# A change to a kernel

A Trainium2 kernel in raw Bass. Each change is traced through the code before it is run; then its result is given, and at the end why.

## The inputs

From the reference program:

~~~python
D_MODEL = 1024
BATCH = 1
SEQ = 256
DEPTH = 1
FOURIER_GROUPS = 4
FOURIER_GROUP_DIM = 128
D_FOURIER = FOURIER_GROUPS * FOURIER_GROUP_DIM
D_CONV = D_MODEL
CONV_WIDTH = 3
N_BRANCHES = 2
D_IN_PROJ = D_FOURIER + 3 * D_CONV + N_BRANCHES * D_MODEL
N_EXPERTS = 16
EC_CAPACITY = 2
D_EXPERT = 2048
N_MOD = 6
RMS_EPS = 1e-6
HEAD_DIM = 64
NSA_HEADS = 8
NSA_KV_GROUPS = 2
NSA_HPG = NSA_HEADS // NSA_KV_GROUPS
NSA_WIDTH = NSA_HEADS * HEAD_DIM
NSA_KV_WIDTH = NSA_KV_GROUPS * HEAD_DIM
CMP_LEN = 32
CMP_STRIDE = 16
CMP_HIDDEN = 2 * HEAD_DIM
SLC_BLOCK = 64
SLC_TOPN = 16
WINDOW = 512
MOBA_HEADS = 8
MOBA_WIDTH = MOBA_HEADS * HEAD_DIM
MOBA_BLOCK = 256
MOBA_TOPK = 3
TOTAL_HEADS = NSA_HEADS + MOBA_HEADS
Q_CHUNK = 32
COL_WIDTHS = (NSA_WIDTH, 6 * NSA_KV_WIDTH, 3 * NSA_HEADS, NSA_WIDTH, 3 * MOBA_WIDTH, MOBA_WIDTH, 2 * D_MODEL)
IN_COLS = NSA_WIDTH + 6 * NSA_KV_WIDTH + 3 * NSA_HEADS + NSA_WIDTH + 3 * MOBA_WIDTH + MOBA_WIDTH + 2 * D_MODEL
DEPTH_3 = 2
def setup_inputs(seed=0):
    out = dict(first_inputs(seed))
    for name, value in second_inputs(seed + 1).items():
        if name != "x":
            out[name + "_2"] = value
    for name, value in third_inputs(seed + 2).items():
        if name != "x":
            out[name + "_3"] = value
    return out
def setup_inputs(seed=0):
    import zlib
    import numpy as np
    out = dict(_drawn_inputs(seed))
    spreads = {}
    factors = {'g_norm_mix': 3.807,
     'b_gate': 8.0,
     'g_norm_moe': 5.534,
     'b_router': 8.0,
     'cmp_pe_k_2': 8.0,
     'na_rpb_3': 6.211,
     'diff_lambda_3': 6.296,
     'diff_subln_3': 2.78,
     'mla_q_norm_3': 8.0,
     'mla_kv_norm_3': 8.0}
    for name, (base, spread) in spreads.items():
        noise = np.random.default_rng([zlib.crc32(name.encode()), seed]).standard_normal(out[name].shape)
        drawn = base * np.exp(spread * noise) if base else spread * noise
        out[name] = __import__('jax').numpy.asarray(drawn.astype(out[name].dtype))
    for name, factor in factors.items():
        out[name] = (out[name] * factor).astype(out[name].dtype)
    return out
~~~

## The kernel

This version passes the check below. Parts that the changes do not touch are left out, as marked.

~~~python
import math
from contextlib import ExitStack
import numpy as np
import concourse.bass as bass
from concourse import mybir
ALU = mybir.AluOpType
ACT = mybir.ActivationFunctionType
AX_X = mybir.AxisListType.X
F32 = mybir.dt.float32
F32R = mybir.dt.float32r
P = 128
T = 256
TT = T // P
D = 1024
# ... lines 15 to 25 left out
HD = 64
NCMP = (T - 32) // 16 + 1
DFF = ((8 * D + 3 * 256 - 1) // (3 * 256)) * 256
FT = DFF // P
LAYERS = 2
# ... lines 31 to 61 left out
    half = 16
# ... lines 63 to 72 left out
    mult = sum(((np.abs(rel) <= w // 2) & (rel % d == 0)).astype(np.int64) for w, d in NDIL)
# ... lines 74 to 77 left out
    at, pos = {}, 0
    for n in names:
        at[n] = (pos, c[n].shape[1])
# ... lines 81 to 86 left out
    return kept, at, dft, np.concatenate([hot, add], axis=1).astype(np.float32)
def slope(i):
    return float(np.float32(2.0 ** (-8.0 * (i + 1) / NHEAD)))
def names(prefix, n):
    return [f"{prefix}{i}" for i in range(n)]
ADA_FIRST = (2, 3, 0, 1)
# ... lines 93 to 95 left out
def with_ada(pieces):
    out = []
    for n in pieces:
        out.append(n)
# ... lines 100 to 107 stand in the diff
          + names("qb", 2) + names("kb", 2) + names("vb", 2) + names("zb", 2)
          + names("mA", 4) + names("mB", 4) + names("yt", 4)
          + ["wa0", "wa1", "wb0", "wb1", "wa2", "wa3", "wb2", "wb3"] + names("wo2_", 4))
AT = {n: i for i, n in enumerate(PIECES)}
LP = (names("n4_", 4) + ["cq", "ckv", "qa0", "cqT", "ckvT", "ka0"] + names("uq", 2) + names("ukv", 2) + ["va0"]
# ... lines 113 to 115 left out
LAT = {n: i for i, n in enumerate(LP)}
# ... lines 117 to 195 left out
CH3 = [("cq", L3AT["win0"], KT, 416, 0, 256, 0, "cq"), ("ckvkr", L3AT["win0"], KT, 416, 256, 160, 0, "ckv")]
# ... lines 197 to 203 left out
C1AT, C2AT, C3AT = ({c[0]: i for i, c in enumerate(ch)} for ch in (CH1, CH2, CH3))
# ... lines 205 to 215 left out
    full = []
# ... lines 217 to 230 left out
def program(nc, a, cst_at, out):
    with ExitStack() as ctx:
        def sb(name, cols, parts=P):
            return ctx.enter_context(nc.sbuf_tensor(name, [parts, cols], F32))[:, :]
        def sem(name):
            return ctx.enter_context(nc.semaphore(name))
# ... lines 237 to 244 left out
        x_moe, xR = twice("xR", 2 * KT * T)
        xR = xR.rearrange("p (c k t) -> p c k t", c=2, k=KT)
        cst = sb("cst", a["c_kept"].shape[1])
        vec1 = sb("vec1", 112)
        vec2 = sb("vec2", 78)
        stat = sb("stat", 512)
        mt2 = sb("mt2", 2 * 512)
        arena, arena_r = twice("arena", ARENA)
        psum = ctx.enter_context(nc.psum_tensor("psum", [P, 8, 512], F32))[:, :, :]
# ... lines 254 to 256 left out
        def R(at, kt, c=2):
            return arena_r[:, at:at + c * kt * T].rearrange("p (c k t) -> p c k t", c=c, k=kt)
        ident, ones = K("ident"), K("ones")
# ... lines 260 to 269 left out
        uf = pl(TT * 512).rearrange("p (t n) -> p t n", t=TT)
        v_at = pl.at
        vT = pl(KT * T).rearrange("p (k t) -> p k t", k=KT)
        cv = pl(KT * (T + 2)).rearrange("p (k t) -> p k t", k=KT)
        b_at = pl.at
        bT = pl(KT * T).rearrange("p (k t) -> p k t", k=KT)
# ... lines 276 to 279 left out
        Bcs = gbT.rearrange("p (g h) t -> p g (h t)", g=4)
        fmR = R(pl.at, 4)
        pl(2 * 4 * T)
        dfts = pl(TT * 2 * T).rearrange("p (k n) -> p k n", k=TT)
        dftg = pl(2 * P).rearrange("p (c n) -> p c n", c=2)
# ... lines 285 to 291 left out
        top = Place(ARENA - KT * 32 - NE)
# ... lines 293 to 298 stand in the diff
        lamprod = early(LAYERS * 2 * 32).rearrange("p (l c n) -> p l c n", l=LAYERS, c=2)
        assert early.at <= ga_at + KT * T
        xn1 = vT.rearrange("p k t -> p (k t)").rearrange("p (t d) -> p t d", t=TT)
        mtmp = uf.rearrange("p t n -> p (t n)")
# ... lines 303 to 336 left out
        p2.at = 3 * D
# ... lines 338 to 372 left out
        p3.at = 3 * D
# ... lines 374 to 387 left out
        mix = p3(TT * D).rearrange("p (t d) -> p t d", t=TT)
# ... lines 389 to 395 left out
        p3.at = act_end
        t5b = p3(8 * TT * T).rearrange("p (h t n) -> p h t n", h=8, t=TT)
        pj.at = p3.at
# ... lines 399 to 404 stand in the diff
            assert _p[0] <= 512
            return stat[:, _p[0] - n:_p[0]]
        neghalf = small(2)
        mod = small(48)
        Am, Bm, Af = small(8), small(8), small(8)
        ssq, rstd = small(2), small(2)
# ... lines 411 to 436 left out
        c_low = [sem(f"c_low{i}") for i in range(3)]
        e_unit = sem("e_unit")
        w3_ready = [sem(f"w3_ready{i}") for i in range(RING)]
# ... lines 440 to 448 stand in the diff
        mod_mm = sem("mod_mm")
# ... lines 450 to 465 left out
        n3_rstd, n3_xn = sem("n3_rstd"), sem("n3_xn")
# ... lines 467 to 477 left out
        act_done = sem("act_done")
# ... lines 479 to 485 stand in the diff
        s_out = sem("s_out")
# ... lines 487 to 489 left out
        def chunk(blk, c):
            _, n, kt, width, c0, cols, at, _ = (CH1, CH2, CH3)[blk][c]
            lo = (n % RING) * SLOT + at
            w, low = (t[:, lo:lo + kt * width].rearrange("p (k c) -> p k c", k=kt)[:, :, c0:c0 + cols]
                      for t in (ring, ring_r))
            h0 = RING * SLOT + (c % 2) * 2048
            high = ring_r[:, h0:h0 + kt * cols].rearrange("p (k c) -> p k c", k=kt)
            return w, high, low
# ... lines 498 to 507 left out
        def piece(eng, i, l=None):
            if l is None:
                eng.wait_ge(g_ready, i + 1)
            else:
                eng.wait_ge(g3_ready, l * LPN + (i + 1))
        def bank_free(eng, i, l=None):
            if i >= 4:
                if l is None:
                    eng.wait_ge(g_free[i % 4], i // 4)
                else:
                    eng.wait_ge(g3_free[i % 4], l * BANK3[i % 4] + i // 4)
        def taken(eng, *idx, l=None):
            for i in sorted({i % 4: i for i in sorted(idx)}.values()):
                if l is None:
                    eng.wait_ge(g_free[i % 4], i // 4 + 1)
                else:
# ... lines 524 to 529 stand in the diff
        def piece_used(eng, blk, c, l=None):
            name = (CH1, CH2, CH3)[blk][c][7]
            if blk < 2:
                piece(eng, AT[name])
            elif name[:2] == "dn":
                eng.wait_ge(w3_dn, l * 10 + (int(name[2:]) + 1))
            else:
                piece(eng, LAT[name], l)
        class Splitter:
            def __init__(self, eng, blk, l=None):
                self.eng, self.blk, self.l, self.next = eng, blk, l, 0
            def ahead(self, c):
                n = len((CH1, CH2, CH3)[self.blk])
                while self.next <= min(c + 2, n - 1):
                    for i in range(2):
                        self.half(self.next, i)
            def half(self, c, i):
                self.split(c, i)
                self.next = c + i
        class High(Splitter):
            def split(self, c, i):
                blk, l = self.blk, self.l
                n = (CH1, CH2, CH3)[blk][c][1]
                if i == 0:
                    if blk == 0:
                        self.eng.wait_ge(w_ready[n % RING], landed(n))
                    elif blk == 1:
                        self.eng.wait_ge(w2_ready[n % RING], landed2(n))
                    else:
                        self.eng.wait_ge(w3_ready[n % RING], landed3(n, l))
                    if c >= 2:
                        piece_used(self.eng, blk, c - 2, l)
                w, high, _ = chunk(blk, c)
                k = halves(blk, c)[i]
                nc.scalar.copy(high[:, k, :], w[:, k, :]).then_inc(c_high[blk], 1)
        class Low(Splitter):
            def split(self, c, i):
                blk, l = self.blk, self.l
                w, high, low = chunk(blk, c)
                base = 0 if l is None else l * (2 * len(CH3))
                k = halves(blk, c)[i]
                self.eng.wait_ge(c_high[blk], base + (2 * c + i + 1))
                nc.vector.tensor_tensor(low[:, k, :], w[:, k, :], high[:, k, :].bitcast(F32),
                                        ALU.subtract).then_inc(c_low[blk], 1)
# ... lines 574 to 604 left out
        def _(sp):
            sp.dma_start(cst, a["c_kept"]).then_inc(in_cst, 16)
            def unit(n, *moves):
                if n >= RING:
                    sp.wait_ge(g_ready, LAST[n - RING] + 1)
                for dst, src in moves:
                    sp.dma_start(dst, src).then_inc(w_ready[n % RING], 16)
# ... lines 612 to 615 left out
            def ada(u):
# ... lines 617 to 621 left out
            for u in ADA_FIRST:
                ada(u)
                if u == ADA_FIRST[1]:
                    sp.dma_start(x, a["x"].rearrange("b (t p) d -> p (b t) d", p=P)).then_inc(in_x, 16)
# ... lines 626 to 635 stand in the diff
                                     a["w_router"].rearrange("l (j p c) e -> p (l j) c e", p=P, c=2)[:, :, c, :]).then_inc(in_moe, 16)
                    sp.dma_start(brow, a["b_router"].partition_broadcast(P).squeeze(1)).then_inc(in_moe, 16)
                    sp.dma_start(gbc, a["g_final"].unsqueeze(0).partition_broadcast(P).squeeze(1)).then_inc(in_moe, 16)
                if UNITS[UAT[f"win{i}"] + 1][:3] == "ada":
                    ada(int(UNITS[UAT[f"win{i}"] + 1][3:]))
# ... lines 641 to 765 left out
        def _(pool):
# ... lines 767 to 788 left out
            def entry_roots(n):
                for t in range(TT):
                    pool.wait_ge(x4_sq, n * 4 + 2 * (t + 1))
                    step(sum_and_eps(rstd[:, t:t + 1], ssq4[:, 2 * t:2 * t + 1], ssq4[:, 2 * t + 1:2 * t + 2]))
                    root(rstd[:, t:t + 1]).then_inc(n3_rstd, 1)
            pool.wait_ge(n_sq, TT)
            step(nc.gpsimd.tensor_scalar(rstd, ssq, EPS, None, ALU.add))
            pool.wait_ge(consts_set, 1)
            root(rstd).then_inc(n_rstd, 1)
# ... lines 798 to 803 left out
            pool.dma_start(na_row, narow[0:56, :]).then_inc(rel_na, 16)
# ... lines 805 to 810 stand in the diff
            pool.dma_start(t5_rep[:, 0:P * REL].rearrange("r (q n) -> r q n", q=P),
# ... lines 812 to 814 left out
            root_of_quarters().then_inc(n_rstd, 1)
            pool.wait_ge(n_rstd, 2)
            pool.wait_ge(mod_done, 4)
            for j in range(4):
                rows_ = slice(32 * j, 32 * j + 32)
# ... lines 820 to 883 left out
        def _(act):
            def square(junk, src, total):
                return nc.scalar.activation(junk, src, ACT.Square, scale=1.0 / math.sqrt(D), accum_out=total)
            def high_rows(first, A, l=None):
                for h in range(4):
                    i = first + h
                    piece(act, i, l)
                    for m in range(2):
                        k = 2 * h + m
                        o = nc.scalar.activation(xR[:, 0, k, :], G(i)[:, m * T:m * T + T], ACT.Copy, scale=A[:, k:k + 1])
                    o.then_inc(n_hi, 1)
# ... lines 895 to 918 left out
            def ada_part(u):
# ... lines 920 to 923 left out
                nc.scalar.copy(part[:, p % 2, :], G(i)).then_inc(g_free[i % 4], 1)
            act.wait_ge(v_cols, 1)
# ... lines 926 to 928 left out
            for t in range(TT):
                square(xn1[:, t, :], x[:, t, :], ssq[:, t:t + 1]).then_inc(n_sq, 1)
            act.wait_ge(lam_s, 1)
            nc.scalar.activation(lamexp, lamsum, ACT.Exp).then_inc(lam_e, 1)
# ... lines 933 to 956 stand in the diff
                high.ahead(C1AT[f"c{h}"])
                if f"c{h}" in ADA_AFTER:
                    ada_part(ADA_AFTER[f"c{h}"])
            for b, (nm, dstT) in enumerate((("ga", gaT), ("gb", gbT))):
                for h in range(4):
# ... lines 962 to 964 left out
                    for m in range(2):
                        k = 2 * h + m
                        o = nc.scalar.activation(dstT[:, k, :], G(i)[:, m * T:m * T + T], ACT.Sigmoid,
                                                 bias=vec1[:, 96 + 8 * b + k:97 + 8 * b + k])
                    o.then_inc(g_free[i % 4], 1)
# ... lines 970 to 995 left out
            for t in range(TT):
                o = nc.scalar.activation(xn2[:, t, :].rearrange("p (j c n) -> p j c n", j=4, c=2),
                                         x[:, t, :].rearrange("p (j n c) -> p j c n", j=4, c=2), ACT.Copy,
                                         scale=rstd[:, t:t + 1])
            o.then_inc(n_xn, 1)
            with act.Fori(0, NE) as e:
                act.wait_ge(e_gath, e + 1)
                nc.scalar.copy(xg, psum[:, 3, 0:T]).then_inc(e_xg, 1)
# ... lines 1004 to 1006 left out
                nc.scalar.copy(hT.rearrange("p s n -> p (s n)"), psum[:, 3, :]).then_inc(e_hT, 1)
# ... lines 1008 to 1010 left out
            for t in range(TT):
# ... lines 1012 to 1019 stand in the diff
                src = G(i) if src is None else src(G(i))
                free = g_free if l is None else g3_free
                return nc.scalar.activation(d, src, func, scale=scale).then_inc(free[i % 4], 1)
# ... lines 1023 to 1071 left out
            for kind, n, *rest in PLAN2:
# ... lines 1073 to 1097 left out
                elif n[:2] == "kb":
# ... lines 1099 to 1102 left out
                    o.then_inc(g_free[i % 4], 1)
# ... lines 1104 to 1114 left out
            high.ahead(C2AT["mB3"])
            for q in range(2):
                for nm in ("wa", "wb"):
# ... lines 1118 to 1129 stand in the diff
                    act.wait_ge(x4_done, n * 4 + (q + 1))
                    square(mix[:, t, c], x[:, t, c], ssq4[:, q:q + 1]).then_inc(x4_sq, 1)
            Q = {"qa0": (0, -SC), "qb0": (2, -((HD // 2) ** -0.5)), "qc0": (0, -SC)}
# ... lines 1133 to 1143 stand in the diff
                    if kind == "job":
# ... lines 1145 to 1204 left out
                for i in range(11):
                    high.ahead(C3AT[f"gu{2 * i}"])
                    if i >= 2:
                        taken(act, LAT[f"gu{2 * i - 3}"], l=l)
                    take(f"gu{2 * i}", silu[i % 2], ACT.Silu, l=l)
# ... lines 1210 to 1215 stand in the diff
            def mm(o, l, r, s=True, e=True):
                return nc.tensor.matmul(o, l, r, start=s, stop=e)
            def unit(n):
                pe.wait_ge(w_ready[n % RING], landed(n))
            def ready(o, l):
                return o.then_inc(g_ready if l is None else g3_ready, 1)
            def rows(i, w, kt, c0, width, xs, l=None):
                bank_free(pe, i, l)
                for t in range(TT):
                    for k in range(kt):
                        o = mm(G(i)[:, t * width:(t + 1) * width], xs[:, k, t * P:t * P + P], w[:, k, c0:c0 + width],
# ... lines 1227 to 1235 stand in the diff
                mm(o, lh, rl, False, False)
# ... lines 1237 to 1249 stand in the diff
            def rows3(i, blk, name, xs, l=None, c0=0, width=256, first=None, counted=None, r=0, count=1):
                wh, wl = opened(i, blk, name, l, r)
                kt = wh.shape[1]
# ... lines 1253 to 1258 stand in the diff
                                (wh[:, k, c0:c0 + width], wl[:, k, c0:c0 + width]), k == 0, k == kt - 1)
                return ready(o, l) if r == count - 1 else o
            def cols3(i, blk, name, xs, l=None, c0=0, ms=2, k0=0, first=None, r=0, count=1):
                wh, wl = opened(i, blk, name, l, r)
                kt = wh.shape[1]
# ... lines 1264 to 1273 stand in the diff
                    if normed is not None and h == 0:
                        pe.wait_ge(normed, at + (t + 1))
# ... lines 1276 to 1283 stand in the diff
            pe.wait_ge(in_cst, 16)
            nc.tensor.transpose(psum[:, 5, 0:112], vrow[0:112, 0, :], ident[0:112, 0:112])
            for c in range(2):
                nc.tensor.transpose(psum[:, 5, 256 + 12 * c:268 + 12 * c], vpair[0:12, c:2 * P:2], ident[0:12, 0:12])
            nc.tensor.transpose(psum[:, 5, 128:206], vrow[0:78, 1, :], ident[0:78, 0:78]).then_inc(v_used, 1)
            pe.wait_ge(in_rel, 48)
            mm(psum[0:8, 7, :], t5tab[0:32, :], t5hot[0:32, :]).then_inc(v_used, 1)
            pe.wait_ge(rel_src, 1)
            pe.wait_ge(c_act, 1)
            def mod_second(u):
# ... lines 1294 to 1302 left out
                else:
# ... lines 1304 to 1306 left out
                    mm(psum[:, 6 + r % 2, :], ones, part[:, ADA_AT[u] % 2, :]).then_inc(mod_mm, 1)
            def mod_first(u):
                i, n = AT[f"ada{u}"], UAT[f"ada{u}"]
                unit(n)
                bank_free(pe, i)
                w = slot(n).rearrange("p (k c) -> p k c", k=KT)
                for k in range(2):
                    for j in range(4):
# ... lines 1315 to 1320 stand in the diff
            mod_second(ADA_FIRST[-1])
# ... lines 1322 to 1356 stand in the diff
                cols3(AT[f"wf{h}"], 0, f"wf{h}", (fmR[:, 0], fmR[:, 1]))
# ... lines 1358 to 1360 left out
            def turn_piece(h):
# ... lines 1362 to 1368 left out
                o.then_inc(g_ready, 1)
# ... lines 1370 to 1571 left out
            for q in range(2):
                for b, nm in ((0, "wa"), (1, "wb")):
                    for h in (2 * q, 2 * q + 1):
                        cols3(AT[f"{nm}{h}"], 1, f"{nm}{h}", (yR[:, 0], yR[:, 1]), k0=4 * b,
                              first=AT[f"yt{2 * b}"] if h == 0 else None)
            for h in range(4):
                rows3(AT[f"wo2_{h}"], 1, f"wo2_{h}", xs, counted=m_done if h == 0 else None)
            with pe.Fori(0, LAYERS) as l:
                def unit3(n):
                    pe.wait_ge(w3_ready[n % RING], landed3(n, l))
                def W3(n, kt, c, at=0):
                    return slot(n)[:, at:at + kt * c].rearrange("p (k c) -> p k c", k=kt)
                def turn3(j):
                    if PAIR3[j]:
                        x_, need = k_both, l * NPAIR3 + (sum(PAIR3[:j]) + 1)
# ... lines 1587 to 1593 stand in the diff
                    if kind == "job":
# ... lines 1595 to 1609 left out
                    if n in win:
                        (rows3 if n[0] == "v" or n == "cq" else cols3)(i, 2, n, xs, l, r=r, count=count,
                                                                       first=LAT["n4_0"] if n == "cq" else None)
# ... lines 1613 to 1650 left out
                for h in range(4):
                    rows3(LAT[f"wo3_{h}"], 2, f"wo3_{h}", (mixR[:, 0], mixR[:, 1]), l,
                          first=LAT["mix0"] if h == 0 else None)
# ... lines 1654 to 1674 left out
        def _(dve):
            v = nc.vector
            xs = (xR[:, 0], xR[:, 1])
            def temp(h, k=2):
                return mt2[:, 512 * (h % 2):512 * (h % 2) + 512].rearrange("p (k t) -> p k t", k=k)
            def parts(src, xs, ks):
# ... lines 1681 to 1697 stand in the diff
                    dve.wait_ge(n_hi, done + h + 1)
                    for m in range(2):
                        k = 2 * h + m
                        o = v.scalar_tensor_tensor(xR[:, 1, k, :], G(i)[:, m * T:m * T + T], A[:, k:k + 1],
                                                   xR[:, 0, k, :].bitcast(F32), ALU.mult, ALU.subtract)
                    o.then_inc((g_free if l is None else g3_free)[i % 4], 1)
            def low_turned(i, d, ks, done, l=None):
                dve.wait_ge(y_hi, done)
                v.tensor_tensor(d[:, 1, ks, :], pair(G(i)), d[:, 0, ks, :].bitcast(F32),
                                ALU.subtract).then_inc((g_free if l is None else g3_free)[i % 4], 1)
            def normed(xn):
                dve.wait_ge(n_rstd, 1)
# ... lines 1710 to 1712 left out
            def pair(ap):
                return ap.rearrange("p (k t) -> p k t", k=2)
# ... lines 1715 to 1744 left out
            v.tensor_tensor(mod[:, 0:16], psum[:, 4, 0:16], vec1[:, 0:16], ALU.add)
            v.drain()
# ... lines 1747 to 1766 stand in the diff
                i = AT[f"c{h}"]
                low.ahead(C1AT[f"c{h}"])
# ... lines 1769 to 1773 left out
                v.tensor_tensor(cv[:, 2 * h:2 * h + 2, 1:T + 1], pair(G(i)), vT[:, 2 * h:2 * h + 2, :],
                                ALU.mult).then_inc(g_free[i % 4], 1)
# ... lines 1776 to 1916 left out
            for t in range(TT):
# ... lines 1918 to 1925 stand in the diff
                i = AT[name]
# ... lines 1927 to 1930 left out
                o.then_inc(g_free[i % 4], 1)
# ... lines 1932 to 1937 left out
            o.then_inc(g_free[i % 4], 1)
# ... lines 1939 to 2006 left out
                    v.tensor_tensor_reduce(sbuf[:, b, 0:nk], scored, J["bias"], 1.0, 3e38,
                                           ALU.add, ALU.min, jmin[:, b:b + 1]).then_inc(m_, 1)
# ... lines 2009 to 2058 left out
            for q in range(2):
                for nm, gate in (("wa", mAT), ("wb", mBT)):
                    for h in (2 * q, 2 * q + 1):
# ... lines 2062 to 2067 left out
                        if nm == "wb":
# ... lines 2069 to 2072 left out
                            parts(temp(h), xs, slice(2 * h, 2 * h + 2)).then_inc(m_done, 1)
# ... lines 2074 to 2082 left out
            def entry(n, t):
                if n == LAYERS and t == 0:
# ... lines 2085 to 2103 stand in the diff
            for q in range(4):
                t, c = q // 2, slice(512 * (q % 2), 512 * (q % 2) + 512)
                v.scalar_tensor_tensor(x[:, t, c], mixn[:, t, c], rstd[:, t:t + 1], x[:, t, c], ALU.mult,
                                       ALU.add).then_inc(x4_done, 1)
# ... lines 2108 to 2130 left out
            for l in range(LAYERS):
# ... lines 2132 to 2142 left out
                def finish3(j):
                    if PAIR3[j]:
# ... lines 2145 to 2153 stand in the diff
                        continue
# ... lines 2155 to 2234 left out
                for i in range(11):
# ... lines 2236 to 2239 left out
                    v.tensor_tensor(temp(i), pair(G(n)), pair(silu[i % 2]), ALU.mult).then_inc(g3_free[n % 4], 1)
                    v.drain()
                    parts(temp(i), (actR[:, 0], actR[:, 1]), slice(2 * i, 2 * i + 2)).then_inc(act_done, 1)
# ... lines 2243 to 2247 left out
                for q in range(4):
                    i = LAT[f"down{q}"]
                    piece(dve, i, l)
# ... lines 2251 to 2258 stand in the diff
          "cmp_pe_k_2", "cmp_w1_k_2", "cmp_w2_k_2", "cmp_pe_v_2", "cmp_w1_v_2", "cmp_w2_v_2", "w_branch_a_2",
# ... lines 2260 to 2275 left out
~~~

## The check

Each version is built for the chip and then run in the instruction-level simulator with its race detector on. The run must end, and the outputs must be finite and agree with the reference within bounds. A version can fail by a data race, a semaphore race, a deadlock, NaN or inf, wrong values, a read of memory that it has not written, or a refusal by the build. The simulator fills memory that was never written with NaN and refuses most reads of bytes that still belong to an earlier tile.

## Change 1, to the kernel above

~~~diff
--- before.py
+++ after.py
@@ -100,8 +100,9 @@
         if n in ADA_AFTER:
             out.append(f"ada{ADA_AFTER[n]}")
     return out
-PIECES = ([f"ada{u}" for u in ADA_FIRST] + names("n1_", 4) + names("uf", 2) + names("dfta", 4) + names("dftb", 2)
-          + with_ada(names("v", 4) + names("b", 4) + names("c", 4) + names("ga", 4) + names("gb", 4))
+PIECES = ([f"ada{u}" for u in ADA_FIRST] + names("uf", 2)
+          + ["v0"] + names("dfta", 4) + with_ada(["v1"]) + names("dftb", 2)
+          + with_ada(names("v", 4)[2:] + names("b", 4) + names("c", 4) + names("ga", 4) + names("gb", 4))
           + names("wf", 4) + names("wc", 4) + ["wo0", "wo1", "n2_0", "wo2", "n2_1", "wo3", "n2_2", "n2_3"]
           + ["rt", "lg", "pt", "pm"]
           + names("n3_", 4) + names("qa", 2) + ["kc", "ks", "vs", "kw", "vw", "hp", "za0", "hk", "za1", "kcT", "vcn"]
@@ -293,6 +294,7 @@
         wr = top(KT * 32).rearrange("p (k e) -> p k e", k=KT)
         brow = top(NE)
         assert pl.at <= ARENA - KT * 32 - NE
+        moved = bT[:, 0:4, :].rearrange("p (a b) t -> p a b t", a=2)
         early = Place(ga_at)
         t5hot, diladd = early(REL), early(REL)
         lamraw = early(LAYERS * P).rearrange("p (l n) -> p l n", l=LAYERS)
@@ -399,6 +401,7 @@
         sbuf3 = pj(4 * T).rearrange("p (b n) -> p b n", b=4)
         qmT = pj(4 * T).rearrange("p (k t) -> p k t", k=4)
         kmT = pj(4 * T).rearrange("p (k t) -> p k t", k=4)
+        scaled = mt2[:, 512:512 + TT * P].rearrange("p (t n) -> p t n", t=TT)
         silu = [sbuf3[:, 2 * b:2 * b + 2, :].rearrange("p b n -> p (b n)") for b in range(2)]
         def small(n, _p=[0]):
             _p[0] += n
@@ -440,9 +443,13 @@
         g_ready = sem("g_ready")
         g_free = [sem(f"g_free{i}") for i in range(4)]
         in_x, in_cst, in_vec, in_b1 = sem("in_x"), sem("in_cst"), sem("in_vec"), sem("in_b1")
+        in_dft = sem("in_dft")
         in_moe = sem("in_moe")
         consts_set = sem("consts_set")
-        n_sq, n_ms, n_rstd, n_xn = sem("n_sq"), sem("n_ms"), sem("n_rstd"), sem("n_xn")
+        n1_full = sem("n1_full")
+        n1_turned, n1_low = sem("n1_turned"), sem("n1_low")
+        n1_hi = sem("n1_hi")
+        n_sq, n_rstd, n_xn = sem("n_sq"), sem("n_rstd"), sem("n_xn")
         v_used = sem("v_used")
         v_cols = sem("v_cols")
         c_act = sem("c_act")
@@ -479,7 +486,7 @@
         k_both = sem("k_both")
         k_s, k_min, k_exp, k_t, k_p, k_o, k_done = (sem(n) for n in ("k_s", "k_min", "k_exp", "k_t", "k_p", "k_o", "k_done"))
         in_post = sem("in_post")
-        kb_done, gn_done, m_done, y_done, x4_done = (sem(n) for n in ("kb_done", "gn_done", "m_done", "y_done", "x4_done"))
+        kb_done, m_done, y_done, x4_done = (sem(n) for n in ("kb_done", "m_done", "y_done", "x4_done"))
         j_s, j_min, j_exp, j_t, j_p, j_o, j_done = (sem(n) for n in ("j_s", "j_min", "j_exp", "j_t", "j_p", "j_o", "j_done"))
         q_bias, q_s, q_min, q_exp, q_norm, q_t, q_p, q_o, q_done = (
             sem(n) for n in ("q_bias", "q_s", "q_min", "q_exp", "q_norm", "q_t", "q_p", "q_o", "q_done"))
@@ -524,6 +531,8 @@
                     eng.wait_ge(g3_free[i % 4], l * BANK3[i % 4] + (i // 4 + 1))
         def G(i):
             return psum[:, i % 4, :]
+        def N1(h):
+            return psum[:, (5, 6, 7, 0)[h], :]
         def halves(blk, c):
             kt = (CH1, CH2, CH3)[blk][c][2]
             return (slice(0, kt // 2), slice(kt // 2, kt))
@@ -626,10 +635,12 @@
             for i in range(11):
                 win(i)
                 if i == 0:
+                    sp.dma_start(dfts, a["c_dft"][:, 0:TT * 2 * T].rearrange("p (k n) -> p k n", k=TT)).then_inc(in_dft, 16)
+                    sp.dma_start(dftg, a["c_dft"][:, TT * 2 * T:].rearrange("p (k n) -> p k n", k=2)).then_inc(in_dft, 16)
+                if i == 3:
                     sp.dma_start(gate_m, a["b_ada"][:, 2 * D:3 * D].partition_broadcast(P).squeeze(1)).then_inc(in_b1, 16)
                     sp.dma_start(gate_f, a["b_ada"][:, 5 * D:6 * D].partition_broadcast(P).squeeze(1)).then_inc(in_b1, 16)
-                    sp.dma_start(dfts, a["c_dft"][:, 0:TT * 2 * T].rearrange("p (k n) -> p k n", k=TT)).then_inc(in_b1, 16)
-                    sp.dma_start(dftg, a["c_dft"][:, TT * 2 * T:].rearrange("p (k n) -> p k n", k=2)).then_inc(in_b1, 16)
+                if i == 5:
                     sp.wait_ge(consts_set, 6)
                     for c in range(2):
                         sp.dma_start(wr.rearrange("p (j c) e -> p j c e", c=2)[:, :, c, 0:NE],
@@ -805,6 +816,7 @@
             pool.wait_ge(rel_src, 1)
             pool.dma_start(t5_row, t5vec[0:8, :]).then_inc(rel_st, 16)
             pool.wait_ge(rel_na, 16 * 9)
+            pool.wait_ge(g_ready, AT["uf0"] + 1)
             pool.dma_start(na_rep.rearrange("r (q n) -> r q n", q=GRID_W),
                            na_row.unsqueeze(1).broadcast_to([56, GRID_W, NAREL])).then_inc(rel_na, 16)
             pool.wait_ge(rel_st, 16)
@@ -933,24 +945,45 @@
             for u in ADA_FIRST:
                 ada_part(u)
             high = High(act, 0)
-            high.ahead(-1)
-            for i in (AT["uf0"], AT["uf1"]):
-                high.ahead(C1AT[f"uf{i - AT['uf0']}"])
+            def high_moved(h):
+                act.wait_ge(n1_turned, h + 1)
+                if h % 2 == 0:
+                    act.wait_ge(n1_full, h // 2 + 1)
+                for full in (False, True)[:1 + h % 2]:
+                    for m in range(2):
+                        k = 2 * h + m
+                        d = moved[:, h // 2, m, :] if full else xR[:, 0, k, :]
+                        o = nc.scalar.activation(d, N1(h)[:, m * T:m * T + T], ACT.Identity, bias=mod[:, k:k + 1],
+                                                 scale=Am[:, k:k + 1])
+                o.then_inc(n1_hi, 1)
+            high.half(0, 0)
+            high_moved(0)
+            high.half(0, 1)
+            for h in range(1, 4):
+                high_moved(h)
+            for i in range(2):
+                high.half(1, i)
+            def taken_rows(nm, dstT, h):
+                i = AT[f"{nm}{h}"]
                 piece(act, i)
-                h = i - AT["uf0"]
+                nc.scalar.copy(dstT[:, 2 * h:2 * h + 2, :],
+                               G(i).rearrange("p (k t) -> p k t", k=2)).then_inc(g_free[i % 4], 1)
+            for h in range(2):
+                i = AT[f"uf{h}"]
+                piece(act, i)
                 nc.scalar.copy(uf[:, :, 256 * h:256 * h + 256],
                                G(i).rearrange("p (t n) -> p t n", t=TT)).then_inc(g_free[i % 4], 1)
+                high.ahead(C1AT[f"uf{h}"])
+            taken_rows("v", vT, 0)
+            high.ahead(C1AT["v0"])
             for g in range(4):
                 i = AT[f"dfta{g}"]
                 piece(act, i)
                 nc.scalar.copy(Bcs[:, g, :], G(i)).then_inc(g_free[i % 4], 1)
             for nm, dstT in (("v", vT), ("b", bT)):
-                for h in range(4):
-                    i = AT[f"{nm}{h}"]
+                for h in range(nm == "v", 4):
                     high.ahead(C1AT[f"{nm}{h}"])
-                    piece(act, i)
-                    nc.scalar.copy(dstT[:, 2 * h:2 * h + 2, :],
-                                   G(i).rearrange("p (k t) -> p k t", k=2)).then_inc(g_free[i % 4], 1)
+                    taken_rows(nm, dstT, h)
                     if f"{nm}{h}" in ADA_AFTER:
                         ada_part(ADA_AFTER[f"{nm}{h}"])
             for h in range(4):
@@ -1012,8 +1045,10 @@
                 act.wait_ge(xg_done, t + 1)
                 square(xn2[:, t, :], mixn[:, t, :], ssqg[:, t:t + 1]).then_inc(x2_sq, 1)
             high = High(act, 1)
+            for i in range(2):
+                high.half(0, i)
+            high_rows(AT["n3_0"], vec2[:, 0:8])
             high.ahead(-1)
-            high_rows(AT["n3_0"], vec2[:, 0:8])
             def take(name, d, func=ACT.Copy, scale=1.0, src=None, l=None):
                 i = AT[name] if l is None else LAT[name]
                 piece(act, i, l)
@@ -1118,12 +1153,17 @@
                     for h in (2 * q, 2 * q + 1):
                         high.ahead(C2AT[f"{nm}{h}"])
             for h in range(4):
-                high.ahead(C2AT[f"wo2_{h}"])
+                if h < 3:
+                    high.ahead(C2AT[f"wo2_{h}"])
                 i = AT[f"wo2_{h}"]
                 piece(act, i)
                 for t in range(TT):
                     o = square(yjunk[:, t, 256 * h:256 * h + 256], G(i)[:, t * T:t * T + T], ssq4[:, 4 * t + h:4 * t + h + 1])
                 o.then_inc(w_sq, 1)
+                if h == 2:
+                    high = High(act, 2, 0)
+                    for j in range(2):
+                        high.half(0, j)
             def entry_squares(n):
                 for q in range(4):
                     t, c = q // 2, slice(512 * (q % 2), 512 * (q % 2) + 512)
@@ -1133,11 +1173,10 @@
             KP = {"ka0": [(HD * f, HD, knP[:, :, f, :]) for f in range(2)],
                   "kb0": [(HD * f + 32 * c, 32, kdP[:, :, f, c, :]) for f in range(2) for c in range(2)]}
             KP["kc0"] = KP["ka0"]
-            with act.Fori(0, LAYERS) as l:
+            for l in range(LAYERS):
                 entry_squares(l)
-                high = High(act, 2, l)
+                high_rows(LAT["n4_0"], Am, l)
                 high.ahead(-1)
-                high_rows(LAT["n4_0"], Am, l)
                 for kind, n, *_ in PLAN3:
                     if kind == "part":
                         continue
@@ -1210,6 +1249,11 @@
                     high.ahead(C3AT[f"gu{2 * i + 1}"])
                 for i in range(11):
                     high.ahead(C3AT[f"dn{i}"])
+                if l + 1 < LAYERS:
+                    piece_used(act, 2, C3AT["dn9"], l)
+                    high = High(act, 2, l + 1)
+                    for j in range(2):
+                        high.half(0, j)
             entry_squares(LAYERS)
         @block.tensor
         def _(pe):
@@ -1227,9 +1271,14 @@
                                k == 0, k == kt - 1)
                 return ready(o, l)
             def split_ready(blk, name, l):
+                split_half(blk, name, l, 1)
+                return chunk(blk, (C1AT, C2AT, C3AT)[blk][name])[1:]
+            def split_half(blk, name, l, i):
                 c = (C1AT, C2AT, C3AT)[blk][name]
-                pe.wait_ge(c_low[blk], (0 if l is None else l * (2 * len(CH3))) + 2 * (c + 1))
-                return chunk(blk, c)[1:]
+                pe.wait_ge(c_low[blk], (0 if l is None else l * (2 * len(CH3))) + (2 * c + i + 1))
+            def second_half(k, kt, blk, name, l):
+                if k == kt // 2:
+                    split_half(blk, name, l, 1)
             def product(o, lhs, rhs, first, last):
                 (lh, ll), (rh, rl) = lhs, rhs
                 mm(o, lh, rh, first, False)
@@ -1237,13 +1286,16 @@
                 return mm(o, ll, rh, False, last)
             def follow(first, k, l):
                 if first is not None and k % 2 == 0:
-                    taken(pe, first + k // 2, l=l)
+                    if first == "n1":
+                        pe.wait_ge(n1_low, k // 2 + 1)
+                    else:
+                        taken(pe, first + k // 2, l=l)
             def opened(i, blk, name, l, r):
                 if r > 0:
                     return chunk(blk, (C1AT, C2AT, C3AT)[blk][name])[1:]
-                w = split_ready(blk, name, l)
+                split_half(blk, name, l, 0)
                 bank_free(pe, i, l)
-                return w
+                return chunk(blk, (C1AT, C2AT, C3AT)[blk][name])[1:]
             def part_of(n, kt, r, count):
                 steps = [(m, k) for m in range(n) for k in range(kt)]
                 return steps[len(steps) * r // count:len(steps) * (r + 1) // count]
@@ -1253,6 +1305,7 @@
                 for t, k in part_of(TT, kt, r, count):
                     ts = slice(t * P, t * P + P)
                     follow(first if t == 0 else None, k, l)
+                    second_half(k if t == 0 else None, kt, blk, name, l)
                     if counted is not None and t == 0 and k % 2 == 0:
                         pe.wait_ge(counted, k // 2 + 1)
                     o = product(G(i)[:, t * width:(t + 1) * width], (xs[0][:, k, ts], xs[1][:, k, ts]),
@@ -1264,10 +1317,19 @@
                 for m, k in part_of(ms, kt, r, count):
                     cs = slice(c0 + m * P, c0 + m * P + P)
                     follow(first if m == 0 else None, k, l)
+                    second_half(k if m == 0 else None, kt, blk, name, l)
                     o = product(G(i)[:, m * T:m * T + T], (wh[:, k, cs], wl[:, k, cs]),
                                 (xs[0][:, k0 + k, :], xs[1][:, k0 + k, :]), k == 0, k == kt - 1)
                 return ready(o, l) if r == count - 1 else o
-            def turn_x(first, src, l=None, normed=None, at=0):
+            def turn_first(h):
+                if h == 3:
+                    taken(pe, AT[f"ada{ADA_FIRST[0]}"])
+                for m in range(2):
+                    for t in range(TT):
+                        k = 2 * h + m
+                        o = nc.tensor.transpose(N1(h)[:, m * T + t * P:m * T + t * P + P], xn1[:, t, k * P:k * P + P], ident)
+                o.then_inc(n1_turned, 1)
+            def turn_x(first, src, l=None, normed=None, at=0, by=None):
                 for h in range(4):
                     bank_free(pe, first + h, l)
                 for t, h in [(t, 2 * b + h) for b in range(2) for t in range(TT) for h in range(2)]:
@@ -1276,8 +1338,11 @@
                     i = first + h
                     for m in range(2):
                         k = 2 * h + m
-                        o = nc.tensor.transpose(G(i)[:, m * T + t * P:m * T + t * P + P],
-                                                src[:, t, k * P:k * P + P], ident)
+                        d, rows_ = G(i)[:, m * T + t * P:m * T + t * P + P], src[:, t, k * P:k * P + P]
+                        if by is None:
+                            o = nc.tensor.transpose(d, rows_, ident)
+                        else:
+                            o = mm(d, rows_, by[:, t, :])
                     if t == TT - 1:
                         ready(o, l)
             pe.wait_ge(in_vec, 16 * 15)
@@ -1315,6 +1380,11 @@
                         o = mm(G(i)[32 * j:32 * j + 32, :], csil[:, 2 * j + k, :], w[:, 2 * j + k, :], k == 0, k == 1)
                 o.then_inc(g_ready, 1)
             for p, u in enumerate(ADA_FIRST):
+                if p == 2:
+                    pe.wait_ge(n_xn, 1)
+                    pe.wait_ge(v_cols, 1)
+                    for h in range(4):
+                        turn_first(h)
                 mod_first(u)
                 if p >= 1:
                     mod_second(ADA_FIRST[p - 1])
@@ -1322,35 +1392,35 @@
             def W(n, kt, c, at=0):
                 return slot(n)[:, at:at + kt * c].rearrange("p (k c) -> p k c", k=kt)
             xs = (xR[:, 0], xR[:, 1])
-            pe.wait_ge(n_xn, 1)
-            turn_x(AT["n1_0"], xn1)
             for h in range(2):
-                rows3(AT[f"uf{h}"], 0, f"uf{h}", xs, first=AT["n1_0"] if h == 0 else None)
-            taken(pe, AT["uf0"], AT["uf1"])
-            pe.wait_ge(in_b1, 16 * 4)
-            for g in range(4):
-                i = AT[f"dfta{g}"]
-                bank_free(pe, i)
-                for k in range(TT):
-                    o = mm(G(i), uf[:, k, g * P:g * P + P], dfts[:, k, :], k == 0, k == 1)
-                o.then_inc(g_ready, 1)
-            for h in range(2):
-                i = AT[f"dftb{h}"]
-                bank_free(pe, i)
-                for m in range(2):
-                    g = 2 * h + m
-                    taken(pe, AT[f"dfta{g}"])
-                    for c in range(2):
-                        o = mm(G(i)[:, m * T:m * T + T], dftg[:, c, :], Bcs[:, g, c * T:c * T + T], c == 0, c == 1)
-                o.then_inc(g_ready, 1)
+                rows3(AT[f"uf{h}"], 0, f"uf{h}", xs, first="n1" if h == 0 else None)
             prior = None
             for nm in ("v", "b", "c", "ga", "gb"):
                 for h in range(4):
                     cols3(AT[f"{nm}{h}"], 0, f"{nm}{h}", xs)
+                    if f"{nm}{h}" == "v0":
+                        taken(pe, AT["uf0"], AT["uf1"])
+                        pe.wait_ge(in_dft, 16 * 2)
+                        for g in range(4):
+                            i = AT[f"dfta{g}"]
+                            bank_free(pe, i)
+                            for k in range(TT):
+                                o = mm(G(i), uf[:, k, g * P:g * P + P], dfts[:, k, :], k == 0, k == 1)
+                            o.then_inc(g_ready, 1)
                     if f"{nm}{h}" in ADA_AFTER:
                         mod_first(ADA_AFTER[f"{nm}{h}"])
                     elif h % 2 == 0 and prior in ADA_AFTER:
                         mod_second(ADA_AFTER[prior])
+                    if f"{nm}{h}" == "v1":
+                        for c_ in range(2):
+                            i = AT[f"dftb{c_}"]
+                            bank_free(pe, i)
+                            for m in range(2):
+                                g = 2 * c_ + m
+                                taken(pe, AT[f"dfta{g}"])
+                                for c in range(2):
+                                    o = mm(G(i)[:, m * T:m * T + T], dftg[:, c, :], Bcs[:, g, c * T:c * T + T], c == 0, c == 1)
+                            o.then_inc(g_ready, 1)
                     prior = f"{nm}{h}"
             taken(pe, AT["dftb0"], AT["dftb1"])
             for h in range(4):
@@ -1587,7 +1657,7 @@
                     else:
                         x_, need = k_exp, l * NJ3 + (j + 1)
                     turn(j, job3(j, l), x_, need, k_p, l * NT3 + TURN3[j], k_t, sbuf3)
-                turn_x(LAT["n4_0"], mix, l, n3_xn, l * 4)
+                turn_x(LAT["n4_0"], x, l, n3_xn, l * 4, scaled)
                 win = ("qa0", "ka0", "va0", "qb0", "kb0", "vb0", "qc0", "kc0", "vc0", "cq")
                 done = set()
                 for kind, n, *rest in PLAN3:
@@ -1681,17 +1751,19 @@
                 v.tensor_copy(xs[0][:, ks, :], src)
                 v.drain()
                 return v.tensor_tensor(xs[1][:, ks, :], src, xs[0][:, ks, :].bitcast(F32), ALU.subtract)
-            def modulated(first, A, B):
-                for h in range(4):
-                    i = first + h
-                    piece(dve, i)
-                    d = temp(h)
-                    for m in range(2):
-                        k = 2 * h + m
-                        v.tensor_scalar(d[:, m, :], G(i)[:, m * T:m * T + T], A[:, k:k + 1], B[:, k:k + 1],
+            def low_moved(h):
+                full = moved[:, h // 2, :, :] if h % 2 else temp(h // 2)
+                v.drain()
+                dve.wait_ge(n1_hi, h + 1)
+                v.tensor_tensor(xs[1][:, 2 * h:2 * h + 2, :], full, xs[0][:, 2 * h:2 * h + 2, :].bitcast(F32),
+                                ALU.subtract).then_inc(n1_low, 1)
+            def full_moved(h):
+                dve.wait_ge(n1_turned, h + 1)
+                for m in range(2):
+                    k = 2 * h + m
+                    o = v.tensor_scalar(temp(h // 2)[:, m, :], N1(h)[:, m * T:m * T + T], Am[:, k:k + 1], mod[:, k:k + 1],
                                         ALU.mult, ALU.add)
-                    v.drain()
-                    parts(d, xs, slice(2 * h, 2 * h + 2)).then_inc(g_free[i % 4], 1)
+                o.then_inc(n1_full, 1)
             def low_rows(first, A, done, l=None):
                 for h in range(4):
                     i = first + h
@@ -1747,20 +1819,26 @@
             v.scalar_tensor_tensor(Am, mod[:, 8:16], 1.0, vec1[:, 48:56], ALU.add, ALU.mult)
             v.drain()
             low = Low(dve, 0)
+            full_moved(0)
+            low.half(0, 0)
+            low_moved(0)
+            low.half(0, 1)
+            full_moved(2)
+            for h in range(1, 4):
+                low_moved(h)
             for i in range(2):
-                low.half(0, i)
-            modulated(AT["n1_0"], Am, mod[:, 0:8])
-            low.ahead(-1)
+                low.half(1, i)
             for h in range(2):
                 low.ahead(C1AT[f"uf{h}"])
-            for h in range(2):
-                i = AT[f"dftb{h}"]
-                piece(dve, i)
-                parts(pair(G(i)), (fmR[:, 0], fmR[:, 1]), slice(2 * h, 2 * h + 2)).then_inc(g_free[i % 4], 1)
             for nm in "vb":
                 for h in range(4):
                     low.ahead(C1AT[f"{nm}{h}"])
-            dve.wait_ge(in_b1, 16 * 4)
+                    if f"{nm}{h}" == "v1":
+                        for c in range(2):
+                            i = AT[f"dftb{c}"]
+                            piece(dve, i)
+                            parts(pair(G(i)), (fmR[:, 0], fmR[:, 1]), slice(2 * c, 2 * c + 2)).then_inc(g_free[i % 4], 1)
+            dve.wait_ge(in_b1, 16 * 2)
             gate_half(0)
             gate_half(1)
             for h in range(4):
@@ -1918,8 +1996,10 @@
                 dve.wait_ge(x3_both, t + 1)
                 v.tensor_scalar(xn3[:, t, :], mixn[:, t, :], rboth[:, t:t + 1], None, ALU.mult).then_inc(n_xn, 1)
             low = Low(dve, 1)
+            for i in range(2):
+                low.half(0, i)
+            low_rows(AT["n3_0"], vec2[:, 0:8], 0)
             low.ahead(-1)
-            low_rows(AT["n3_0"], vec2[:, 0:8], 0)
             for c in ("qa0", "qa1", "kc"):
                 low.ahead(C2AT[c])
             def doubled(name, d):
@@ -2085,19 +2165,24 @@
                     dve.wait_ge(in_fin, 16)
                 dve.wait_ge(n3_rstd, n * 3 + t + 1)
                 if n < LAYERS:
-                    v.tensor_scalar(mix[:, t, :], x[:, t, :], rstd[:, t:t + 1], None, ALU.mult).then_inc(n3_xn, 1)
+                    v.tensor_scalar(scaled[:, t, :], ident, rstd[:, t:t + 1], None, ALU.mult).then_inc(n3_xn, 1)
                 else:
                     v.scalar_tensor_tensor(x[:, t, :], x[:, t, :], rstd[:, t:t + 1], gbc, ALU.mult,
                                            ALU.mult).then_inc(y_out, 1)
             layer_vectors(0)
             dve.wait_ge(in_post, 16)
             for h in range(4):
-                low.ahead(C2AT[f"wo2_{h}"])
+                if h < 3:
+                    low.ahead(C2AT[f"wo2_{h}"])
                 i = AT[f"wo2_{h}"]
                 c = slice(256 * h, 256 * h + 256)
                 dve.wait_ge(w_sq, h + 1)
                 v.tensor_tensor(mixn[:, :, c], G(i).rearrange("p (t n) -> p t n", t=TT),
                                 gbc[:, c].unsqueeze(1).broadcast_to([P, TT, 256]), ALU.mult).then_inc(g_free[i % 4], 1)
+                if h == 2:
+                    low = Low(dve, 2, 0)
+                    for j in range(2):
+                        low.half(0, j)
             v.drain()
             dve.wait_ge(x3_done, TT)
             dve.wait_ge(n_rstd, 3)
@@ -2145,9 +2230,8 @@
                         finish(j - 1, job3(j, l), None, None, k_o, l * NT3 + (TURN3[j] + 1), k_done)
                     else:
                         finish(j, job3(j, l), k_exp, l * NJ3 + (j + 1), k_o, l * NT3 + (TURN3[j] + 1), k_done)
-                low = Low(dve, 2, l)
+                low_rows(LAT["n4_0"], Am, 4 + l * 8, l)
                 low.ahead(-1)
-                low_rows(LAT["n4_0"], Am, 4 + l * 8, l)
                 behind = []
                 for at, (kind, n, *_) in enumerate(PLAN3):
                     if kind == "part":
@@ -2251,8 +2335,12 @@
                     xq = x[:, q // 2, 512 * (q % 2):512 * (q % 2) + 512]
                     v.tensor_tensor(xq, G(i), xq, ALU.add).then_inc(g3_free[i % 4], 1)
                     v.drain().then_inc(x4_done, 1)
+                    if q == 0 and l + 1 < LAYERS:
+                        low = Low(dve, 2, l + 1)
                     if q >= 2:
                         entry(l + 1, q - 2)
+                    elif l + 1 < LAYERS:
+                        low.half(0, q)
     return nc
 INPUTS = ["x", "c", "w_ada", "b_ada", "g_norm_mix", "w_in", "b_gate", "w_fourier", "w_conv", "w_conv_out", "w_o",
           "g_norm_moe", "w_router", "b_router", "w_gate_e", "w_up_e", "w_down_e", "g_final", "norm_pre_2", "w_in_2",
~~~

### Trace

1. Hunks in order.
 - `PIECES`: the four `n1_*` pieces go; `uf0`, `uf1` follow the `ada` pieces directly, then `v0`, `dfta`, `v1`, `dftb`.
 - `moved` is a view of `bT`; `scaled` is `mt2[:, 512:768]`.
 - New semaphores `in_dft`, `n1_full`, `n1_turned`, `n1_low`, `n1_hi`; `n_ms` and `gn_done` go.
 - `N1(h)` maps to PSUM banks 5, 6, 7, 0.
 - SP loads move: the DFT tables at win 0, gates at win 3, router data at win 5. A pool wait on `uf0` is added.
 - ACT: `high_moved`, half splits, `taken_rows`; early splits before `n3`, during `wo2_` and at layer ends; a Python loop replaces `act.Fori`.
 - PE: waits per weight half, `follow` accepts `"n1"`, `turn_first`, `turn_x` with `by`, `dfta` after `v0`, `dftb` after `v1`.
 - DVE: `full_moved`, `low_moved`, `entry` writes `scaled`, splits are reordered.

2. Piece numbers and banks. `ADA_FIRST` has four units, so `ada2`, `ada3`, `ada0`, `ada1` are pieces 0 to 3 and `uf0` is piece 4, `uf1` 5, `v0` 6, `dfta0..3` 7 to 10. `G(i)` is `psum[:, i % 4, :]`: `uf0` gets bank 0, `uf1` bank 1, `v0` bank 2. `N1(3)` is also bank 0. How does `N1(3)` share bank 0 with pieces 0 and 4?

3. The older side: `turn_first(3)` runs at p == 2, after pieces 0 and 1 were issued. It does `taken(pe, AT[f"ada{ADA_FIRST[0]}"])`, which is `g_free[0] >= 1`. ACT raises that by `nc.scalar.copy(part...).then_inc(g_free[i % 4], 1)` on piece 0. So the copy out of bank 0 precedes the transposes. That side is closed. Pieces 2 and 3 use banks 2 and 3 and do not touch it.

4. The other banks of `N1`. Bank 5 held the vector columns and bank 7 the t5 product; PE waits on `v_cols` and `rel_src` before `turn_first`; the readers' increments lie in left-out lines. Banks 6 and 7 are written by the `else` branch of `mod_second`, whose condition is left out; units 0 to 3 feed `mod[:, 0:16]`, which is taken from bank 4. Gate units come in the later loop, after both `uf` pieces.

5. The chain that starts the `n1` work. DVE computes `mod`, `Am`, then `full_moved(0)` waits `n1_turned >= 1`, reads bank 5 and raises `n1_full` to 1. ACT issues `high.half(0, 0)`, raising `c_high[0]` to 1, then `high_moved(0)` waits `n1_turned >= 1` and `n1_full >= 1`, reads bank 5 and raises `n1_hi` to 1. DVE's `low.half(0, 0)` needs `c_high[0] >= 1`, raises `c_low[0]` to 1; `low_moved(0)` needs `n1_hi >= 1` and raises `n1_low` to 1. No cycle here. ACT's bias and scale, `mod` and `Am`, are covered by `n1_full`, which follows them on DVE past a `drain`. For h = 1, `moved[:, 0]` is written by ACT and read after `n1_hi >= 2`; for h = 2, `full_moved(2)` fills `temp(1)` and `low_moved(2)` reads that. The sources agree.

6. The newer side of bank 0: `rows3(AT["uf0"], 0, "uf0", xs, first="n1")`. `opened` runs `split_half(0, "uf0", None, 0)`, which waits `c_low[0] >= 2*0 + 0 + 1 = 1`. Then `bank_free(pe, 4)` waits `g_free[0] >= 4 // 4 = 1`, the same count that step 3 already met by the copy of piece 0. Readers of `N1(3)` raise `n1_hi` and `n1_low`, never `g_free[0]`. So `bank_free` does not see them.

7. Does `follow` hold it? First trip, t = 0, k = 0: `pe.wait_ge(n1_low, k // 2 + 1)` is `n1_low >= 1`. Then `product` writes `G(4)[:, 0:256]`, bank 0 columns 0 to 255, with `first` true. At k = 1 there is no wait and three more matmuls write the same columns. At k = 2 the wait is `n1_low >= 2`; at k = 4, 3, with `second_half` asking `c_low[0] >= 2`; only at k = 6 is `n1_low >= 4` asked, three pairs of k after the first write.

8. What reads bank 0 meanwhile? `high_moved(3)` reads `N1(3)[:, 0:256]` for k = 6 and `N1(3)[:, 256:512]` for k = 7, twice each, since h is odd. On ACT it follows `high_moved(0)`, `high.half(0, 1)`, `high_moved(1)` and `high_moved(2)`. `n1_low >= 1` requires only `n1_hi >= 1`, the end of `high_moved(0)`. Nothing the PE waits on before its k = 0 matmul follows `high_moved(3)`.

9. Is there another wait between the first-unit loop and `uf0`? The printed lines are `mod_second(ADA_FIRST[-1])`, `W`, `xs` and the loop. `mod_second` feeds `mod`, so it precedes every `high_moved` and cannot wait for one. The matmul of k = 0 therefore overwrites columns 0 to 255 of `N1(3)` while ACT's read is unordered after it. By the skill page on PSUM, TensorE writing while ScalarE reads one bank and quadrant is a collision as well. In practice ACT still has a weight half and two `high_moved` calls ahead, so the overwrite comes first on ordinary timing.

10. Remaining places, briefly. `in_dft` takes two DMAs and PE waits 32; `in_b1` drops to two DMAs and DVE waits 32. Both agree. `half` sets `next = c + i`: after (0,0), (0,1), (1,0), (1,1) it is 0, 1, 1, 2, so `ahead` resumes at chunk 2. `turn_x` with `by` multiplies `x` slices, as stationary operand, by a diagonal of `rstd`, giving the transposed scaled rows; both operands lie in SBUF. `scaled` lies where `temp(1)` lies; `entry` writes it after the down products, when the layer's `temp` uses are past, as far as printed. ACT unrolled against PE's loop keeps the same counts, since apart from the early splits under `if l + 1 < LAYERS` `l` only enters wait values. Whether chunk 0 of block 3 may reuse the high buffer beside `wo2_3` depends on the parity of `len(CH2)`, which is left out.

11. Weighing. The bank 0 conflict between `uf0` and `N1(3)` needs no special schedule: the PE's waits never cover ACT's read, and it comes early in the kernel. Wrong values would follow from it, but the race detector meets the unordered pair first. No build refusal or deadlock was found ahead of it. The forecast is a data race in PSUM bank 0.

Verdict before the run: it fails with a data race (chance of passing: 4 in 100).

### Result

The version failed with a data race.

~~~text
PsumBankConflict: PSUM bank conflict (core 0): Activation READ(psum) and the earlier PE WRITE(psum) both use PSUM bank 0, partitions 0-31, and nothing orders them: the earlier instruction is PE instruction #75 and engine Activation is only synchronized with PE instructions through #69.
Prior Instruction I-2555 :  PE Matmult out=[dt.float32@psum_set:[[4096, 128], [1, 256]]] in=[dt.float32r@ring_r_set+20736:[[24576, 128], [1, 256]], dt.float32r@xR_r_set+2304:[[4096, 128], [1, 128]]] start_tensor_calc=False stop_tensor_calc=False tile_size=(128, 128) tile_position=(0, 0) 
Current Instruction I-700 : ACT Activation wait:S[n1_turned]>=4 out=[dt.float32r@xR_r_set+1536:[[4096, 128], [1, 256]]] in=[dt.float32@psum_set:[[4096, 128], [1, 256]], dt.float32@stat_set+8:[[512, 128], [1, 1]], dt.float32@stat_set+56:[[512, 128], [1, 1]], 0] func=ActivationFunctionType.Identity 
~~~

## Trying a fix

Steps 6 to 9 found it: PE write I-2555 (#75) is `uf0` in bank 0; ACT read I-700, waiting `n1_turned` >= 4, is `high_moved(3)`; PE #69 bounds ACT's knowledge. Giving `N1(3)` bank 1 puts `uf1`, already behind `n1_low` >= 4, next there, preserving overlap.

~~~diff
--- before.py
+++ after.py
@@ -533,5 +533,5 @@
             return psum[:, i % 4, :]
         def N1(h):
-            return psum[:, (5, 6, 7, 0)[h], :]
+            return psum[:, (5, 6, 7, 1)[h], :]
         def halves(blk, c):
             kt = (CH1, CH2, CH3)[blk][c][2]
@@ -1324,5 +1324,5 @@
             def turn_first(h):
                 if h == 3:
-                    taken(pe, AT[f"ada{ADA_FIRST[0]}"])
+                    taken(pe, AT[f"ada{ADA_FIRST[1]}"])
                 for m in range(2):
                     for t in range(TT):
~~~

Bank 1 is free once ACT has copied piece 1, which `taken` now awaits; pieces 2 and 3 avoid it, and `uf1` follows the `n1_low` >= 4 wait inside `uf0`. The new wait is likely no deadlock, since piece 1 is issued before it, though `ada_part` is partly left out. A hidden second fault in the early splits of block 3 or in `moved` remains the main risk. Chance of passing: 84 in 100.

The patched version passed the check.

The pass confirms that the patch cures the fault in the simulator; the patched version was not run on a chip. It keeps `uf0`'s first `n1_low` wait at 1 and adds no wait. One wait changes its piece: PE now waits for the copy of piece 1, not piece 0, before `turn_first(3)`. The forecast on `ada_part` guessed at left-out lines. No run tried either edit alone.

## Why change 1 failed

The rule, from the code and the message: a PSUM bank may be rewritten only by a write that is ordered after the last read of its old value. Across engines a wait on the increment of the read, or of a later compute instruction of its engine, gives that, and so does a wait on an increment whose engine had itself waited for one of these.

Before the change, `n1_*` were pieces whose reader raised `g_free`, so `bank_free` protected them.

A chip is open to the same fault: values not yet read can be overwritten, and the Trainium skill's page on PSUM makes a simultaneous TensorE write and ScalarE read of one bank and quadrant a collision. Not run there.

The trace in hindsight. The forecast was right. Steps 6 to 8 decided it, and step 9's order, overwrite before read, is the one the message shows.

One statement in step 11 is false: "the PE's waits never cover ACT's read". `n1_low >= 4` at k = 6 does cover it, as step 7 had counted; k = 0 to 5 of t = 0, 18 matmuls, are uncovered. The repair puts `uf1` behind that wait.

Step 6 is wrong in one clause: only ACT reads `N1(3)`, and it raises `n1_hi`. `n1_low` is raised by DVE in `low_moved(3)`, which reads `moved` after `n1_hi >= 4`. The step's conclusion about `bank_free` holds.

Step 4 rested on left-out lines for banks 5 to 7, step 9 on the mostly unseen body of `mod_second`, step 10 on the unseen `CH2`. The patched version keeps those parts, so its pass clears them in the simulator only.

To carry over. When a change takes a PSUM value out of a counted bank rotation, check that the first write of the bank's next writer is ordered after the value's last read, directly or through another engine's count, because a rotation count that no longer includes that reader, or a wait for the first quarter only, leaves the later quarters open.
